# A change to a kernel

A Trainium2 kernel in Tile. Each change is traced through the code before it is run; then its result is given, and at the end why.

## The inputs

From the reference program:

~~~python
D_MODEL = 1024
BATCH = 1
SEQ = 512
DEPTH = 1
GRID_W = 64
CTX_LEN = 256
EPS = 1e-6
N_MOD = 6
MLA_V = 128
MLA_HEADS = D_MODEL // MLA_V
MLA_NOPE = 128
MLA_ROPE = 64
MLA_QK = MLA_NOPE + MLA_ROPE
MLA_Q_RANK = 3 * D_MODEL // 4
MLA_KV_RANK = D_MODEL // 4
MLA_WIDTH = MLA_HEADS * MLA_V
ROPE_BASE = 10000.0
Q_BLOCK = 128
HG_DK = 128
HG_HEADS = D_MODEL // HG_DK
HG_DV = D_MODEL // HG_HEADS
HG_FDIM = HG_HEADS * HG_DK
HG_WIDTH = HG_HEADS * HG_DV
HG_CHUNK = 64
N_EXPERTS = 32
TOP_K = 4
D_EXPERT = D_MODEL
SWIGLU_LIMIT = 7.0
SWIGLU_ALPHA = 1.702
MOE_BLOCK = 128
IN_SPLITS = (MLA_Q_RANK, MLA_KV_RANK + MLA_ROPE, HG_FDIM, HG_FDIM, HG_FDIM, HG_WIDTH, HG_WIDTH, D_MODEL, D_MODEL)
D_IN = MLA_Q_RANK + MLA_KV_RANK + MLA_ROPE + 3 * HG_FDIM + 2 * HG_WIDTH + 2 * D_MODEL
kernel_name = 'hybrid_mla_hgrn2_moe_diffusion_block'
_drawn_inputs = setup_inputs
def setup_inputs(seed: int = 0) -> dict:
    key = jax.random.key(seed)
    ks = jax.random.split(key, 24)
    f32 = jnp.float32
    nrm = lambda k, shape, scale: jax.random.normal(k, shape, f32) * scale
    gain = lambda k, shape: 1.0 + 0.02 * jax.random.normal(k, shape, f32)
    return {
        'x': nrm(ks[0], (BATCH, SEQ, D_MODEL), 1.0),
        'c': nrm(ks[1], (BATCH, D_MODEL), 1.0),
        'ctx': nrm(ks[2], (BATCH, CTX_LEN, D_MODEL), 1.0),
        'c_ctx': nrm(ks[3], (D_MODEL,), 1.0),
        'w_mod': nrm(ks[4], (DEPTH, D_MODEL, N_MOD * D_MODEL), 0.5 * D_MODEL ** -0.5),
        'b_mod': nrm(ks[5], (DEPTH, N_MOD * D_MODEL), 0.02),
        'norm_mix_g': gain(ks[6], (DEPTH, D_MODEL)),
        'w_in': nrm(ks[7], (DEPTH, D_MODEL, D_IN), D_MODEL ** -0.5),
        'mla_q_norm_g': gain(ks[8], (DEPTH, MLA_Q_RANK)),
        'w_q_b': nrm(ks[9], (DEPTH, MLA_Q_RANK, MLA_HEADS * MLA_QK), MLA_Q_RANK ** -0.5),
        'mla_kv_norm_g': gain(ks[10], (DEPTH, MLA_KV_RANK)),
        'w_kv_b': nrm(ks[11], (DEPTH, MLA_KV_RANK, MLA_HEADS * (MLA_NOPE + MLA_V)), MLA_KV_RANK ** -0.5),
        'hg_lb_logits': nrm(ks[12], (2, DEPTH + 1, HG_FDIM), 1.0),
        'hg_norm_g': gain(ks[13], (DEPTH, HG_DV)),
        'w_out': nrm(ks[14], (DEPTH, D_MODEL, D_MODEL), D_MODEL ** -0.5),
        'norm_ffn_g': gain(ks[15], (DEPTH, D_MODEL)),
        'w_router': nrm(ks[16], (DEPTH, D_MODEL, N_EXPERTS), D_MODEL ** -0.5),
        'b_router': nrm(ks[17], (DEPTH, N_EXPERTS), 0.01),
        'w_gate_up': nrm(ks[18], (DEPTH, N_EXPERTS, D_MODEL, 2 * D_EXPERT), D_MODEL ** -0.5),
        'b_gate_up': nrm(ks[19], (DEPTH, N_EXPERTS, 2 * D_EXPERT), 0.01),
        'w_down': nrm(ks[20], (DEPTH, N_EXPERTS, D_EXPERT, D_MODEL), D_EXPERT ** -0.5),
        'b_down': nrm(ks[21], (DEPTH, N_EXPERTS, D_MODEL), 0.01),
        'final_norm_g': gain(ks[22], (D_MODEL,)),
    }
def setup_inputs(seed=0):
    import zlib
    import numpy as np
    out = dict(_drawn_inputs(seed))
    spreads = {}
    factors = {'ctx': 4.152,
     'norm_mix_g': 7.195,
     'mla_q_norm_g': 8.0,
     'w_q_b': 2.748,
     'mla_kv_norm_g': 8.0,
     'hg_lb_logits': 4.328,
     'hg_norm_g': 8.0,
     'norm_ffn_g': 18.007,
     'b_router': 44.184,
     'b_gate_up': 64.0,
     'b_down': 200.0,
     'final_norm_g': 23.976}
    for name, (base, spread) in spreads.items():
        noise = np.random.default_rng([zlib.crc32(name.encode()), seed]).standard_normal(out[name].shape)
        drawn = base * np.exp(spread * noise) if base else spread * noise
        out[name] = jnp.asarray(drawn.astype(out[name].dtype))
    for name, factor in factors.items():
        out[name] = (out[name] * factor).astype(out[name].dtype)
    return out
~~~

## The kernel

This version passes the check below. Parts that the changes do not touch are left out, as marked.

~~~python
from collections import deque
from contextlib import ExitStack
import numpy as np
import concourse.bass as bass
import concourse.tile as tile
from concourse import mybir
from concourse.bass import ds
from concourse._compat import with_exitstack
F32 = mybir.dt.float32
F32R = mybir.dt.float32r
BF16 = mybir.dt.bfloat16
I32 = mybir.dt.int32
# ... lines 13 to 15 left out
OP = mybir.AluOpType
AX = mybir.AxisListType
PSUM = bass.MemoryType.PSUM
DRAM = bass.MemoryType.DRAM
D = 1024
S = 512
CT = 256
T = S + CT
NH = 8
NE = 32
KD = D // 128
EPS = 1e-6
QR = 768
BIG = float(1 << 20)
SCALE = 192 ** -0.5
C_CC, C_BM, C_GM, C_GQ, C_GKV, C_LB, C_HG = 0, 16, 64, 72, 78, 80, 112
N_COL = 113
# ... lines 33 to 38 stand in the diff
    a = t[:, 0, off:off + 1]
    ap = [list(a.ap[0])]
    if n // (2 * b) > 1:
        ap.append([2 * b, n // (2 * b)])
    ap.append([width + b, 2])
    if b > 1:
        ap.append([1, b])
# ... lines 46 to 50 left out
def tile_block(ctx: ExitStack, tc: tile.TileContext, x, xc, cols, w_mod, b_mod, w_in, w_q_b, w_kv_b,
               w_out, g_ffn, w_r, b_r, w_gu, b_gu, w_dn, b_dn, g_fin, cst, rope, msk, out):
    nc = tc.nc
    V, A, G, PE, SP = nc.vector, nc.scalar, nc.gpsimd, nc.tensor, nc.sync
    const = ctx.enter_context(tc.tile_pool(name="const", bufs=1))
    dram = ctx.enter_context(tc.tile_pool(name="dram", bufs=1, space=DRAM))
    ypool = ctx.enter_context(tc.tile_pool(name="ypool", bufs=18))
# ... lines 58 to 61 left out
    ident = cs[:, K_ID:K_ID + 128]
    ones = const.tile([128, 128], F32, name="ones")
    V.memset(ones, 1.0)
    epsc = const.tile([128, 1], F32, name="epsc")
    V.memset(epsc, EPS)
# ... lines 67 to 72 left out
    rt = ctx.enter_context(tc.tile_pool(name="rt", bufs=1))
# ... lines 74 to 85 left out
    def y2k(dt, nm):
        return ypool.tile([128, S], dt, name=nm, tag="y2k")
    def split(hi, lo, src):
        A.activation(hi, src, AF.Copy)
        V.tensor_tensor(lo, src, hi.bitcast(F32), OP.subtract)
# ... lines 91 to 96 stand in the diff
    hl = hpool.tile([128, KD, T], F32R, name="hl")
    rstack = ExitStack()
    partp = ctx.enter_context(tc.tile_pool(name="partp", bufs=6))
    rawp = rstack.enter_context(tc.tile_pool(name="rawp", bufs=5))
    def ring():
        return rawp.tile([128, D], F32, name="raw")
    def piece(dt=F32R):
        return partp.tile([128, D], dt, name="part")
    def hi_lo():
        return tuple(piece().rearrange("p (k c) -> p k c", k=KD) for _ in range(2))
    sc_c = const.tile([128, KD, 2], F32, name="sc_c")
    ccv = col[:, C_CC:C_CC + 16].rearrange("p (k w) -> p k w", w=2)
    A.activation(sc_c, ccv, AF.Sigmoid)
# ... lines 110 to 116 stand in the diff
            g, r = divmod(i, 8)
            which, kh_ = 1 - r // 4, r % 4
            t = ring().rearrange("p (k c) -> p k c", k=2)
            SP.dma_start(t, w_mod[kh_ * 256:(kh_ + 1) * 256, which * D + g * S:which * D + (g + 1) * S]
                         .rearrange("(k p) c -> p k c", p=128))
            wms.append(t)
        load_wm(0)
        load_wm(1)
        for i in range(6):
            t = pa.tile([128, D], F32, name="xt", bufs=4)
            src = x[i * 128:(i + 1) * 128] if i < 4 else xc[(i - 4) * 128:(i - 3) * 128]
            SP.dma_start(t, src)
            xts.append(t)
# ... lines 130 to 134 left out
        lm = pa.tile([128, 2, 1, NH], F32, name="lm")
        le = pa.tile([128, 2, 2, NH], F32, name="le")
        V.tensor_tensor(lm, lg[:, :, 0:1], lg[:, :, 1:2], OP.max)
        V.tensor_tensor(le, lg, lm.broadcast_to([128, 2, 2, NH]), OP.subtract)
        A.activation(le, le, AF.Exp)
# ... lines 140 to 143 left out
        ss = pa.tile([128, 6], F32, name="ss")
        rs = pa.tile([128, 6], F32, name="rs")
        xnT = pa.tile([128, KD, T], F32, name="xnT")
        for i in range(6):
            sq = pa.tile([128, D], BF16, name="sq")
# ... lines 149 to 155 stand in the diff
            if i % 2:
                A.activation(dst, p, AF.Copy)
            else:
                V.tensor_copy(dst, p)
        ac = pa.tile([128, KD, 2], F32, name="ac")
# ... lines 161 to 173 stand in the diff
                bm = col[:, C_BM + which * KD + 4 * g:C_BM + which * KD + 4 * g + 4]
                dst = (bc if which == 0 else ac)[:, sl]
                V.tensor_tensor(dst, pt, bm[:, :, None].broadcast_to([128, 4, 2]), OP.add)
                if which == 1:
                    gm = col[:, C_GM + 4 * g:C_GM + 4 * g + 4]
                    V.scalar_tensor_tensor(dst, dst, 1.0, gm[:, :, None].broadcast_to([128, 4, 2]),
                                           op0=OP.add, op1=OP.mult)
            for k in range(4 * g, 4 * g + 4):
                hf = pa.tile([128, T], F32, name="hf", bufs=2)
                for j, (a, b) in enumerate(((0, S), (S, T))):
# ... lines 184 to 186 left out
    HT = T // 2
    def halves(ps):
        return ps[:, :, :HT]
    def by_half(a):
        return a.rearrange("p (a b) -> p a b", a=2)
    def load_split(c0, width=128):
        raw = ring()[:, :KD * width].rearrange("p (k c) -> p k c", k=KD)
        SP.dma_start(raw, w_in[:, c0:c0 + width].rearrange("(k p) c -> p k c", p=128))
        hi, lo = hi_lo()
        for r in range(128 // width):
            rs_ = slice(r * width, (r + 1) * width)
            split(hi[:, :, rs_], lo[:, :, rs_], raw)
        return hi, lo
    def three(ps, parts, wh, wl, xh, xl, first, last):
        for n, (w, x) in enumerate(((wh, xh), (wh, xl), (wl, xh))):
            for j, (a, b) in enumerate(parts):
                PE.matmul(ps[:, j, :b - a], w, x[:, a:b], start=first and n == 0, stop=last and n == 2)
    ALL, LAT = ((0, HT), (HT, T)), ((0, S),)
    def project(ps, w, parts):
# ... lines 206 to 213 stand in the diff
        for c in range(4):
            V.tensor_copy(mk[:, :, c * 128:(c + 1) * 128], mkf[:, :896].rearrange("p (l t) -> p l t", l=7))
        def mod_row(j):
            acc = ring()
            for k in range(KD):
                raw = ring()
                SP.dma_start(raw, w_mod[k * 128:(k + 1) * 128, j * D:(j + 1) * D])
                if k == 0:
# ... lines 222 to 245 stand in the diff
                A.activation(by_half(s[kind]), full, AF.Sigmoid)
# ... lines 247 to 257 stand in the diff
                s["q"] = hg.tile([128, S], F32, name="q", bufs=2)
                V.scalar_tensor_tensor(s["q"], lat, 128 ** -0.5, t, op0=OP.mult, op1=OP.mult)
            elif kind == "g":
                t = hg.tile([128, S], F32, name="gt", bufs=2)
                A.activation(t, lat, AF.Sigmoid)
                s["G"] = hg.tile([128, S], F32, name="gate", bufs=2)
                V.scalar_tensor_tensor(s["G"], lat, col[:, C_HG:C_HG + 1], t, op0=OP.mult, op1=OP.mult)
            elif kind == "gh":
                t = hg.tile([128, S], F32, name="gt", bufs=2)
                A.activation(t, lat, AF.Sigmoid)
                V.tensor_tensor(s["G"], s["G"], t, OP.mult)
            else:
                yG[h] = y2k(F32, "yG")
                A.activation(yG[h], lat, AF.Sigmoid)
        def core(h):
            s = st[h]
            tt = hg.tile([128, 2, T], F32, name="tt1")
            for d, kind in enumerate("fb"):
                V.tensor_scalar(tt[:, d], s[kind], lbm[:, d, h:h + 1], lb[:, d, h:h + 1], op0=OP.mult, op1=OP.add)
            kk = hg.tile([128, 2, T], F32, name="kk")
            V.tensor_scalar(kk, tt, -1.0, 1.0, op0=OP.mult, op1=OP.add)
            ks = hg.tile([128, S], F32, name="kc", bufs=2)
            V.tensor_tensor(ks, kk[:, 0, :S], kk[:, 1, :S], OP.add)
            q = s["q"]
            qq = hg.tile([128, 2, S], F32, name="qq")
# ... lines 283 to 289 stand in the diff
            m = T
            for li in range(7):
# ... lines 292 to 352 stand in the diff
            V.reciprocal(s["r"], s["r"])
        def finish(h):
            s = st.pop(h)
# ... lines 356 to 381 stand in the diff
        ch = ml.tile([128, 2, T], F32R, name="ch")
        cl = ml.tile([128, 2, T], F32R, name="cl")
        krh = ml.tile([128, T], F32R, name="krh")
# ... lines 385 to 398 stand in the diff
                cut = by_half if len(parts) > 1 else (lambda a: a)
                raw = mq.tile([128, n, width], F32, name=nm)
# ... lines 401 to 408 stand in the diff
                    else:
# ... lines 410 to 420 stand in the diff
                    split(dst_h[:, j], dst_l[:, j], raw[:, j])
# ... lines 422 to 438 stand in the diff
                nope = aps.tile([128, 2, S], F32, name="sc")
                ropq = aps.tile([128, S], F32, name="acc")
                for kp in range(3):
                    raw = ring()
                    rv = raw[:, :768].rearrange("p (k h c) -> p k h c", k=2, h=2)
# ... lines 444 to 452 left out
                    for sl, acc in enumerate((nope[:, 0:1], nope[:, 1:2], ropq[:, None])):
                        for k in range(2):
                            kk_ = kp * 2 + k
                            three(acc, LAT, h4[:, k, sl], l4[:, k, sl], qh[:, kk_], ql[:, kk_], kk_ == 0, kk_ == 5)
                r = prs.setdefault(pr, {})
                r["qnh"] = mw.tile([128, 2, S], F32R, name="qnh")
                r["qnl"] = mw.tile([128, 2, S], F32R, name="qnl")
                split(r["qnh"], r["qnl"], nope)
# ... lines 461 to 467 stand in the diff
                for j in range(2):
                    own, other = slice(64 * j, 64 * j + 64), slice(64 - 64 * j, 128 - 64 * j)
                    SP.dma_start(qx[other], qr[own])
                    A.activation(r["qs"][own, j], qr[own], AF.Copy)
                    A.activation(r["qs"][other, j], qx[other], AF.Copy)
                    V.tensor_tensor(r["qrl"][own], qr[own], r["qs"][own, j].bitcast(F32), OP.subtract)
                hi, lo = kv_weights(pr, 0)
                r["kh"], r["kl"] = [], []
                for j in range(2):
                    ps = aps.tile([128, 2, S], F32, name="sc")
                    for k in range(2):
                        three(ps, ALL, hi[:, k, j], lo[:, k, j], ch[:, k], cl[:, k], k == 0, k == 1)
                    kh = mw.tile([128, T], F32R, name="kh", bufs=2)
                    kl = mw.tile([128, T], F32R, name="kl", bufs=2)
                    split(by_half(kh), by_half(kl), halves(ps))
                    r["kh"].append(kh)
                    r["kl"].append(kl)
            def kv_weights(pr, part):
                raw = ring()[:, :512].rearrange("p (k h c) -> p k h c", k=2, h=2)
                for k in range(2):
                    src = w_kv_b[k * 128:(k + 1) * 128, pr * 512:(pr + 1) * 512].rearrange("p (h c) -> p h c", h=2)
                    SP.dma_start(raw[:, k], src[:, :, part * 128:part * 128 + 128])
# ... lines 490 to 492 left out
            def pair_values(pr):
                hi, lo = kv_weights(pr, 1)
                r = prs.setdefault(pr, {})
                r["vh"] = mw.tile([128, 6, 2, 128], F32R, name="vh")
                r["vl"] = mw.tile([128, 6, 2, 128], F32R, name="vl")
                for tp in range(3):
                    ps = aps.tile([128, 2, 2, 128], F32, name="tp")
                    for t2 in range(2):
                        ts_ = slice((2 * tp + t2) * 128, (2 * tp + t2 + 1) * 128)
                        for k in range(2):
                            st_, en = k == 0, k == 1
                            PE.matmul(ps[:, t2], ch[:, k, ts_], hi[:, k], start=st_, stop=False)
                            PE.matmul(ps[:, t2], ch[:, k, ts_], lo[:, k], start=False, stop=False)
                            PE.matmul(ps[:, t2], cl[:, k, ts_], hi[:, k], start=False, stop=en)
                    split(r["vh"][:, 2 * tp:2 * tp + 2], r["vl"][:, 2 * tp:2 * tp + 2], ps)
            def scores(h):
                r = prs[h // 2]
                j = h % 2
                hs = slice(j * 64, (j + 1) * 64)
                P = []
                for qt in range(4):
                    qs = slice(qt * 128, (qt + 1) * 128)
                    ps = aps.tile([128, 2, S], F32, name="sc")
# ... lines 516 to 518 left out
                    for n, (lhs, rhs) in enumerate(terms):
                        for i, (a, e) in enumerate(ALL):
                            PE.matmul(ps[:, i, :HT], lhs, rhs[:, a:e], start=n == 0, stop=n == 4)
                    ps = halves(ps)
                    mx = mw.tile([128, 4], F32, name="mx", bufs=3)
                    V.tensor_reduce(out=mx[:, 0:1], in_=ps, axis=AX.XY, op=OP.max)
                    V.tensor_scalar(mx[:, 1:2], mx[:, 0:1], -SCALE, None, op0=OP.mult)
                    p = mw.tile([128, T], F32, name="P", bufs=8)
                    A.activation(by_half(p), ps, AF.Exp, scale=SCALE, bias=mx[:, 1:2], accum_out=mx[:, 2:3])
                    V.reciprocal(mx[:, 3:4], mx[:, 2:3])
                    V.tensor_scalar(p, p, mx[:, 3:4], None, op0=OP.mult)
                    P.append(p)
                return P
            def values(h, P):
                r = prs[h // 2]
                j = h % 2
                acc = aps.tile([128, S], F32, name="acc")
                for kt in range(6):
                    tp = aps.tile([128, S], F32, name="tp")
                    for qt in range(4):
                        PE.transpose(tp[:, qt * 128:(qt + 1) * 128], P[qt][:, kt * 128:(kt + 1) * 128], ident)
# ... lines 540 to 572 left out
    right = ctx.enter_context(tc.tile_pool(name="slr", bufs=1, side="right"))
# ... lines 574 to 576 left out
    bias_t = bpool.tile([128, 3, S], F32R, name="bias")
# ... lines 578 to 585 left out
        for part in (0, 2, 1):
# ... lines 587 to 593 left out
    def load_chunk(i, queue=SP):
        key, src = chunks[n_loaded[0]]
# ... lines 596 to 610 left out
        ps = pspool.tile([128, 512], F32, name=tag)
# ... lines 612 to 620 left out
    with tc.tile_pool(name="wo", bufs=2, side="right") as wo:
# ... lines 622 to 645 left out
        for j in range(3):
            raw = y2k(F32, "raw_b")
            src, n, c0 = (b_gu, 2 * D, j * D) if j < 2 else (b_dn, D, 0)
# ... lines 649 to 670 left out
        pb = aps.tile([128, 512], F32, name="acc")
# ... lines 672 to 675 left out
        def out_half(mix, t, n, k0=0, k1=KD):
            ts_, ns = slice(t * 128, (t + 1) * 128), slice(n * S, (n + 1) * S)
            for k in range(k0, k1):
                hi, lo = ws[k]
                PE.matmul(mix[:, n], yh[k][:, ts_], hi[:, ns], start=k == 0, stop=False)
                PE.matmul(mix[:, n], yh[k][:, ts_], lo[:, ns], start=False, stop=False)
                PE.matmul(mix[:, n], yl[k][:, ts_], hi[:, ns], start=False, stop=k == KD - 1)
        def residual(t, mix, st_, n):
            ns = slice(n * S, (n + 1) * S)
            x1, h2, sm, hT = st_
            V.tensor_tensor(h2[:, ns], mix[:, n], mrows[:, 0, ns], OP.mult)
            V.tensor_tensor(x1[:, ns], h2[:, ns], x1[:, ns], OP.add)
            A.activation(h2[:, ns], x1[:, ns], AF.Square, accum_out=sm[:, n:n + 1])
        def turn(st_, n):
            x1, h2, sm, hT = st_
            p = aps.tile([128, 4, 128], F32, name="tp")
            for k in range(4):
                PE.transpose(p[:, k], x1[:, (4 * n + k) * 128:(4 * n + k + 1) * 128], ident)
            return A.activation(hT[:, 4 * n:4 * n + 4], p, AF.Copy).ins
        def second_norm(t, st_):
            ts_ = slice(t * 128, (t + 1) * 128)
            x1, h2, sm, hT = st_
            G.tensor_tensor(sm[:, 0:1], sm[:, 0:1], sm[:, 1:2], OP.add)
            rstd_small(sm[:, 2:3], sm[:, 0:1], D, 1)
            V.scalar_tensor_tensor(h2, x1, sm[:, 2:3], mrows[:, 2], op0=OP.mult, op1=OP.mult)
            G.tensor_tensor(h2, h2, mrows[:, 1], OP.add)
            (A if t == 3 else SP).dma_start(h2d[ts_], h2)
        def route(t, st_):
            x1, h2, sm, hT = st_
            pl = aps.tile([128, 512], F32, name="acc")
            for k in range(KD):
                PE.matmul(pl[:, :NE], hT[:, k], wrt[:, k], start=k == 0, stop=k == KD - 1)
# ... lines 708 to 722 left out
        def rank(t, mx, oh, red, ixf):
            pr_ = aps.tile([128, 512], F32, name="acc")
            for t2 in range(t):
                PE.matmul(pr_[:, :NE], oneb, selb[:, t2], start=t2 == 0, stop=False)
# ... lines 727 to 731 left out
        def weights_of(t, st_, mx, oh, red, ixf):
            x1, h2, sm, hT = st_
# ... lines 734 to 736 left out
            A.activation(p4, mx[:, :4], AF.Exp, bias=sm[:, 3:4], accum_out=sm[:, 4:5])
# ... lines 738 to 745 left out
            V.tensor_copy(info[:, t, :, 5], red[:, 1])
            V.tensor_tensor(info[:, t, :, 6], red[:, 1], info[:, t, :, 5], OP.subtract)
        def state(t):
            return (xts[t], wo.tile([128, D], F32, name="h2"), wo.tile([128, 64], F32, name="sm"),
                    wo.tile([128, KD, 128], F32, name="hT", bufs=1))
# ... lines 751 to 770 stand in the diff
            with tc.high_priority():
                residual(t, mixes[t], sts[t], 1)
        for i in range(3):
            load_chunk(i)
# ... lines 775 to 780 left out
        with tc.high_priority():
            ps = aps.tile([128, 512], F32, name="acc")
# ... lines 783 to 789 left out
    astack.close()
    left = ctx.enter_context(tc.tile_pool(name="sll", bufs=1))
    for i in range(12, 16):
        pools[i] = left
    xgs = [piece(F32) for _ in range(2)]
    for xg in xgs:
        G.memset(xg, 0.0)
    yt = piece(F32)
    glus = [piece(F32).rearrange("p (a b) -> p a b", a=2) for _ in range(3)]
    n_glu = [0]
    free = deque((3, 4, 14, 15))
    def borrow(dt=F32):
        i = free.popleft()
        free.append(i)
        return buffer(i, dt)
    with tc.tile_pool(name="mo", bufs=2) as mo, tc.tile_pool(name="eps", bufs=2, space=PSUM) as eps:
        def overflow_blocks():
            pc = eps.tile([128, 4, 128], F32, name="tp").rearrange("p a b -> p (a b)")
# ... lines 808 to 815 left out
            le = borrow().rearrange("p a (b e) -> p a b e", e=NE)[:, :, :16]
# ... lines 817 to 828 left out
            h, l = y2k(F32R, nm + "h"), y2k(F32R, nm + "l")
            split(h, l, ps)
            return h.rearrange("p (k s) -> p k s", s=128), l.rearrange("p (k s) -> p k s", s=128)
        def gather(xg, idx):
            return G.indirect_dma_start(out=xg, out_offset=None, in_=h2d,
                                        in_offset=bass.IndirectOffsetOnAxis(ap=idx, axis=0),
                                        bounds_check=S - 1, oob_is_err=False).ins
        def scatter(ps, idx, pb):
            A.activation(yt, ps.rearrange("p a b -> p (a b)"), AF.Copy, scale=pb)
            store(yt, idx)
        def store(yt, idx):
            G.indirect_dma_start(out=pairs, out_offset=bass.IndirectOffsetOnAxis(ap=idx, axis=0),
                                 in_=yt, in_offset=None, bounds_check=4 * S - 1, oob_is_err=False)
        def inputs(xg):
            r = []
            for a in range(2):
                p = eps.tile([128, 4, 128], F32, name="tp")
                for k in range(4):
                    PE.transpose(p[:, k], xg[:, (4 * a + k) * 128:(4 * a + k + 1) * 128], ident)
                r.append(half_split(p.rearrange("p a b -> p (a b)"), "xT"))
            return r
        taken, parts = [], {}
        def split_chunk(key):
            i, raw = raws.pop(key)
# ... lines 853 to 855 left out
            free.append(i)
            parts[key] = hi, lo, mine
        def product(ps, key, xT):
            if key not in parts:
                split_chunk(key)
            hi, lo, mine = parts.pop(key)
            free.extend(taken)
            taken[:] = mine
            while n_loaded[0] < len(chunks) and len(free) > SPARE:
                load_chunk(free.popleft())
            for k in range(2):
                a, kk_ = divmod(2 * key[2] + k, 4)
                xh, xl = xT[a][0][:, kk_], xT[a][1][:, kk_]
                for n in range(2):
                    ns = slice(n * S, (n + 1) * S)
                    PE.matmul(ps[:, n], xh, hi[:, k, ns], start=key[2] + k == 0, stop=False)
                    PE.matmul(ps[:, n], xh, lo[:, k, ns], start=False, stop=False)
                for n in range(2):
                    ns = slice(n * S, (n + 1) * S)
                    PE.matmul(ps[:, n], xl, hi[:, k, ns], start=False, stop=False)
        def bias(ps, part, e):
            for n in range(2):
                rs_ = slice(64 * n, 64 * n + 64)
                PE.matmul(ps[:, n], sel[rs_, e:e + 1].to_broadcast([64, 128]), bias_t[rs_, part],
                          start=False, stop=True)
        def glu(ps):
# ... lines 882 to 886 left out
            A.activation(s_, g, AF.Sigmoid, scale=1.702)
# ... lines 888 to 890 left out
        def swiglu(ps):
            g = glu(ps)
            p = eps.tile([128, 4, 128], F32, name="tp")
            for k in range(4):
                PE.transpose(p[:, k], g[:, k * 128:(k + 1) * 128], ident)
# ... lines 896 to 899 left out
        def up(e, n):
# ... lines 901 to 903 left out
            bias(ps, n, e)
            aTs.setdefault(e, []).append(swiglu(ps))
        def down(e):
# ... lines 907 to 909 left out
            bias(ps, 2, e)
# ... lines 911 to 952 left out
        def pair_half(t, n, u, sm, rows, p, first):
            ns = slice(n * S, (n + 1) * S)
# ... lines 955 to 963 left out
        def finish_tile(t, u, rows, p, first):
# ... lines 965 to 970 left out
            (SP if t == 3 else A).dma_start(out[t * 128:(t + 1) * 128], u)
# ... lines 972 to 976 left out
        hold = [free.popleft() for _ in range(3)]
# ... lines 978 to 981 left out
        ps = down(NE - 1)
        A.activation(yt, ps.rearrange("p a b -> p (a b)"), AF.Copy, scale=prob[:, NE - 1:NE])
        for t in range(4):
            p = eps.tile([128, 2, S], F32, name="gu")
            for n in range(2):
                PE.matmul(p[:, n], oh[:, t], yt[:, n * S:(n + 1) * S], start=True, stop=False)
# ... lines 988 to 990 left out
        with tc.For_i(0, n_ov) as i:
# ... lines 992 to 999 left out
            ps = eps.tile([128, 4, 128], F32, name="tp").rearrange("p a b -> p (a b)")
# ... lines 1001 to 1003 left out
            pi = mo.tile([128, 1], I32, name="pi", bufs=1)
            pb = mo.tile([128, 1], F32, name="pb", bufs=1)
            slot_tables(mo, ps, 1, gi, pi, pb)
# ... lines 1007 to 1010 left out
            def transposed(src):
                h = y2k(F32, "oT")
                p = eps.tile([128, 4, 128], F32, name="tp").rearrange("p a b -> p (a b)")
                for k in range(4):
                    PE.transpose(p[:, k * 128:(k + 1) * 128], src[:, k * 128:(k + 1) * 128], ident)
                V.tensor_copy(h, p)
                return h.rearrange("p (k s) -> p k s", s=128)
            def layer(ps, part, xT, w):
                for n in range(2):
                    rs_ = slice(64 * n, 64 * n + 64)
                    PE.matmul(ps[:, n], selc[rs_], bias_t[rs_, part], start=True, stop=False)
                for c in range(4):
                    raw = borrow()
                    SP.dma_start(raw, w(c).rearrange("(k p) c -> p k c", p=128))
                    for k in range(2):
                        kk_ = 2 * c + k
                        for n in range(2):
                            PE.matmul(ps[:, n], xT[kk_ // 4][:, kk_ % 4], raw[:, k, n * S:(n + 1) * S],
                                      start=False, stop=kk_ == KD - 1)
            xT = [transposed(xg[:, a * S:(a + 1) * S]) for a in range(2)]
            aT = []
            for n in range(2):
                ps = eps.tile([128, 2, S], F32, name="gu")
                layer(ps, n, xT, lambda c: w_gu[ds(ev, 1), c * 256:(c + 1) * 256, n * D:(n + 1) * D]
                      .rearrange("e r c -> (e r) c"))
                aT.append(transposed(glu(ps)))
            ps = eps.tile([128, 2, S], F32, name="dn", bufs=1)
            layer(ps, 2, aT, lambda c: w_dn[ds(ev, 1), c * 256:(c + 1) * 256].rearrange("e r c -> (e r) c"))
            scatter(ps, pi, pb)
        with tc.For_i(0, n_any):
            store(yt, pidx[:, NE - 1:NE])
            rows = tail_rows()
            us = load_x1()
            for t in range(4):
                finish_tile(t, us[t], rows, eps.tile([128, 2, S], F32, name="gu"), True)
def _consts():
    p = np.arange(128)
# ... lines 1048 to 1061 left out
    for li in range(7):
        b = 1 << li
        same = (p[:, None] // (2 * b) == p[None, :] // (2 * b)) & (p[:, None] // b != p[None, :] // b)
        msk[:, li] = same
# ... lines 1066 to 1083 left out
def kernel(**inputs):
    import concourse.bacc as _bacc
    from concourse.bass_utils import run_bass_kernel_spmd as _run
# ... lines 1087 to 1089 left out
    for name, a in ins.items():
        arrays[f"in_{name}"] = a
        args.append(nc.dram_tensor(f"in_{name}", a.shape, mybir.dt.from_np(a.dtype), kind="ExternalInput").ap())
    args.append(nc.dram_tensor("out_0", (S, D), F32, kind="ExternalOutput").ap())
# ... lines 1094 to 1097 left out
~~~

## The check

Each version is built for the chip and then run in the instruction-level simulator with its race detector on. The run must end, and the outputs must be finite and agree with the reference within bounds. A version can fail by a data race, a semaphore race, a deadlock, NaN or inf, wrong values, a read of memory that it has not written, or a refusal by the build. The simulator fills memory that was never written with NaN and refuses most reads of bytes that still belong to an earlier tile. Tile gives a tile its slot at its first write; tiles of one tag take their slots in the order in which the code first writes them, while other ready work may be reordered; a deadlock over slots is found when the kernel is built.

## Change 1, to the kernel above

~~~diff
--- before.py
+++ after.py
@@ -33,6 +33,7 @@
 K_ID, K_PERM, K_TRI, K_IOTA = 0, 128, 256, 384
 N_CST = 512
 SPARE = 4
+GAP = 3.6
 OFF_KV, OFF_KR = 768, 1024
 OFF = {"q": 1088, "f": 2112, "b": 3136, "v": 4160, "g": 5184, "gm": 6208, "gh": 7232}
 def comb(t, width, b, n, off=0):
@@ -91,6 +92,14 @@
     def rstd_small(dst, ss, n, w):
         G.tensor_scalar(dst, ss, 1.0 / n, EPS, op0=OP.mult, op1=OP.add)
         G.tensor_tensor(dst, dst, neghalf[:, :w], OP.pow)
+    astack = ExitStack()
+    aps = astack.enter_context(tc.tile_pool(name="aps", bufs=2, space=PSUM))
+    def wide():
+        return aps.tile([128, 2, S], F32, name="sc")
+    def bank():
+        return aps.tile([128, S], F32, name="acc")
+    def blocks():
+        return aps.tile([128, 4, 128], F32, name="tp")
     hstack = ExitStack()
     hpool = hstack.enter_context(tc.tile_pool(name="hpool", bufs=1, side="right"))
     hh = hpool.tile([128, KD, T], F32R, name="hh")
@@ -110,7 +119,7 @@
     V.tensor_tensor(sc_c, sc_c, ccv, OP.mult)
     lb = const.tile([128, 2, NH], F32, name="lb")
     lbm = const.tile([128, 2, NH], F32, name="lbm")
-    with tc.tile_pool(name="pa", bufs=1) as pa, tc.tile_pool(name="pps", bufs=1, space=PSUM) as pps:
+    with tc.tile_pool(name="pa", bufs=1) as pa:
         xts = []
         wms = []
         def load_wm(i):
@@ -149,7 +158,7 @@
             A.activation(sq, xts[i], AF.Square, accum_out=ss[:, i:i + 1])
             rstd_small(rs[:, i:i + 1], ss[:, i:i + 1], D, 1)
             V.tensor_scalar(xts[i], xts[i], rs[:, i:i + 1], None, op0=OP.mult)
-            p = pps.tile([128, KD, 128], F32, name="xp", bufs=2)
+            p = wide().rearrange("p a (k t) -> p (a k) t", t=128)
             for k in range(KD):
                 PE.transpose(p[:, k], xts[i][:, k * 128:(k + 1) * 128], ident)
             dst = xnT[:, :, i * 128:(i + 1) * 128]
@@ -161,13 +170,13 @@
         bc = pa.tile([128, KD, 2], F32, name="bc")
         for g in range(2):
             for which in (1, 0):
-                pm = pps.tile([2, S], F32, name="pm", bufs=2)
+                pm = bank()[:2]
                 for k in range(KD):
                     w = wms[8 * g + 4 * (1 - which) + k // 2]
                     PE.matmul(pm, sc_c[:, k], w[:, k % 2], start=k == 0, stop=k == KD - 1)
                 mr = pa.tile([2, S], F32, name="mr", bufs=2)
                 A.activation(mr, pm, AF.Copy)
-                pt = pps.tile([128, 4, 2], F32, name="pt", bufs=2)
+                pt = blocks()[:, :, :2]
                 for j in range(4):
                     PE.transpose(pt[:, j], mr[:, j * 128:(j + 1) * 128], ident[:2, :2])
                 sl = slice(4 * g, 4 * g + 4)
@@ -206,8 +215,19 @@
         hi, lo = w
         for k in range(KD):
             three(ps, parts, hi[:, k], lo[:, k], hh[:, k], hl[:, k], k == 0, k == KD - 1)
+            yield 3 * sum(max(b - a, 384 // len(parts)) for a, b in parts) / 2400
+    def interleave(main, fill, gap, side=iter(())):
+        debt = 0
+        for _ in main:
+            next(side, None)
+            debt += gap
+            while debt > 0:
+                t = next(fill, None)
+                if t is None:
+                    break
+                debt -= t
     yA, yG = [None] * NH, [None] * NH
-    with tc.tile_pool(name="hg", bufs=1) as hg, tc.tile_pool(name="hps", bufs=2, space=PSUM) as hps:
+    with tc.tile_pool(name="hg", bufs=1) as hg:
         mk = hg.tile([128, 7, S], U8, name="mk")
         mkf = ring()
         SP.dma_start(mkf[:, :896], msk)
@@ -222,24 +242,32 @@
                     V.tensor_scalar(acc, raw, sc_c[:, 0, 0:1], None, op0=OP.mult)
                 else:
                     V.scalar_tensor_tensor(acc, raw, sc_c[:, k, 0:1], acc, op0=OP.mult, op1=OP.add)
+                yield
             row = ring()[:1]
             SP.dma_start(row, b_mod[j:j + 1])
             if j == 4:
                 gr = ring()[:1]
                 SP.dma_start(gr, g_ffn)
-            p = hps.tile([128, 2, S], F32, name="tr", bufs=1)
             for n in range(2):
-                PE.matmul(p[:1, n], ones[:, 0:1], acc[:, n * S:(n + 1) * S], start=True, stop=True)
-            V.tensor_tensor(row, row, p[:1].rearrange("p a b -> p (a b)"), OP.add)
+                ns = slice(n * S, (n + 1) * S)
+                p = blocks().rearrange("p a b -> p (a b)")
+                PE.matmul(p[:1], ones[:, 0:1], acc[:, ns], start=True, stop=True)
+                V.tensor_tensor(row[:, ns], row[:, ns], p[:1], OP.add)
             if j == 4:
                 V.scalar_tensor_tensor(row, row, 1.0, gr, op0=OP.add, op1=OP.mult)
             G.dma_start(mrow[j - 2:j - 1], row)
+            yield
         st = {}
-        def proj(h, kind):
-            w = load_split(OFF[kind] + h * 128)
-            ps = hps.tile([128, 2, S], F32, name="proj")
-            project(ps, w, ALL if kind in "fbv" else LAT)
-            full, lat = halves(ps), ps[:, 0]
+        def projections(jobs):
+            w = [load_split(OFF[kind] + h * 128) for h, kind in jobs[:1]]
+            for i, (h, kind) in enumerate(jobs):
+                if i + 1 < len(jobs):
+                    h2, kind2 = jobs[i + 1]
+                    w.append(load_split(OFF[kind2] + h2 * 128))
+                ps = wide()
+                yield from project(ps, w.pop(0), ALL if kind in "fbv" else LAT)
+                take(h, kind, halves(ps), ps[:, 0])
+        def take(h, kind, full, lat):
             s = st.setdefault(h, {})
             if kind in ("f", "b"):
                 s[kind] = hg.tile([128, T], F32, name="sg", bufs=3)
@@ -247,11 +275,12 @@
             elif kind == "v":
                 vT = hg.tile([128, T], F32, name="sg", bufs=3)
                 A.activation(by_half(vT), full, AF.Copy)
-                p = hps.tile([128, 8, 128], F32, name="tr", bufs=1)
-                for c in range(6):
-                    PE.transpose(p[:, c], vT[:, c * 128:(c + 1) * 128], ident)
                 s["v"] = hg.tile([128, 6, 128], F32, name="vv")
-                A.activation(s["v"], p[:, :6], AF.Copy)
+                for c0, c1 in ((0, 3), (3, 6)):
+                    p = blocks()
+                    for c in range(c0, c1):
+                        PE.transpose(p[:, c - c0], vT[:, c * 128:(c + 1) * 128], ident)
+                    A.activation(s["v"][:, c0:c1], p[:, :c1 - c0], AF.Copy)
             elif kind == "q":
                 t = hg.tile([128, S], F32, name="gt", bufs=2)
                 A.activation(t, lat, AF.Sigmoid)
@@ -283,7 +312,8 @@
             V.tensor_tensor(qq[:, 0], q, tt[:, 1, :S], OP.mult)
             V.tensor_tensor(qq[:, 1], q, tt[:, 0, :S], OP.mult)
             att = hg.tile([128, 4, 128], F32, name="att")
-            p = hps.tile([128, 4, 128], F32, name="lv")
+            yield
+            p = bank().rearrange("p (c t) -> p c t", c=4)
             for c in range(4):
                 PE.matmul(p[:, c], ks[:, c * 128:(c + 1) * 128], q[:, c * 128:(c + 1) * 128], start=True, stop=True)
             V.tensor_tensor(att, p, ident[:, None].broadcast_to([128, 4, 128]), OP.mult)
@@ -292,61 +322,67 @@
                 b = 1 << li
                 kc = hg.tile([128, S], F32, name="kc", bufs=2)
                 A.activation(kc, comb(kk, T, b, S), AF.Copy)
-                p = hps.tile([128, 4, 128], F32, name="lv")
+                yield
+                p = bank().rearrange("p (c t) -> p c t", c=4)
                 for c in range(4):
                     PE.matmul(p[:, c], kc[:, c * 128:(c + 1) * 128], comb(qq, S, b, 128, c * 128),
                               start=True, stop=True)
-                V.copy_predicated(att, mk[:, li].rearrange("p (c t) -> p c t", c=4), p)
                 kv_ = comb(kk, T, b, T)
                 mu = comb_mul(tt, m)
                 if b > 1:
                     mu = bass.AP(tensor=mu.tensor, offset=mu.offset, ap=[list(z) for z in mu.ap] + [[0, b]])
                 V.tensor_tensor(kv_, kv_, mu, OP.mult)
+                m //= 2
+                t2 = hg.tile([128, 2, m], F32, name=f"tt{2 * b}")
+                tv = tt.rearrange("p d (j e) -> p d j e", e=2)
+                V.tensor_tensor(t2, tv[:, :, :, 0], tv[:, :, :, 1], OP.mult)
                 nb = S // (2 * b)
                 for d in range(2):
                     qv = qq[:, d].rearrange("p (j e i) -> p j e i", e=2, i=b)[:, :, d]
                     fv = tt[:, 1 - d, :S // b].rearrange("p (j e) -> p j e", e=2)[:, :, 1 - d:2 - d]
                     V.tensor_tensor(qv, qv, fv.broadcast_to([128, nb, b]), OP.mult)
-                m //= 2
-                t2 = hg.tile([128, 2, m], F32, name=f"tt{2 * b}")
-                tv = tt.rearrange("p d (j e) -> p d j e", e=2)
-                V.tensor_tensor(t2, tv[:, :, :, 0], tv[:, :, :, 1], OP.mult)
+                V.copy_predicated(att, mk[:, li].rearrange("p (c t) -> p c t", c=4), p)
                 tt = t2
             V.tensor_scalar(kk[:, 0, S:S + 128], kk[:, 0, S:S + 128], tt[:, 0, 5:6], None, op0=OP.mult)
             V.tensor_scalar(kk[:, 1, S + 128:], kk[:, 1, S + 128:], tt[:, 1, 4:5], None, op0=OP.mult)
             order = ((4, 5, 0, 1, 2), (4, 5, 3, 2, 1))
-            kT = hg.tile([128, 2, 5, 128], F32, name="kT")
+            kT = hg.tile([128, 10, 128], F32, name="kT")
             v = s["v"]
             sN = hg.tile([128, 2, 4, 128], F32, name="sN")
+            yield
+            turns = [(d, c) for d in range(2) for c in order[d]]
+            for i in range(0, 10, 4):
+                p = blocks()
+                n = min(4, 10 - i)
+                for j, (d, c) in enumerate(turns[i:i + n]):
+                    PE.transpose(p[:, j], kk[:, d, c * 128:(c + 1) * 128], ident)
+                A.activation(kT[:, i:i + n], p[:, :n], AF.Copy)
+            yield
             for d in range(2):
-                p = hps.tile([128, 8, 128], F32, name="tr", bufs=1)
-                for j, c in enumerate(order[d]):
-                    PE.transpose(p[:, j], kk[:, d, c * 128:(c + 1) * 128], ident)
-                A.activation(kT[:, d], p[:, :5], AF.Copy)
-            dS = hps.tile([128, 2, 4, 128], F32, name="tr", bufs=1)
-            for d in range(2):
-                PE.matmul(dS[:, d, 0], kT[:, d, 0], v[:, 4], start=True, stop=False)
-                PE.matmul(dS[:, d, 0], kT[:, d, 1], v[:, 5], start=False, stop=True)
+                dS = blocks()
+                PE.matmul(dS[:, 0], kT[:, 5 * d], v[:, 4], start=True, stop=False)
+                PE.matmul(dS[:, 0], kT[:, 5 * d + 1], v[:, 5], start=False, stop=True)
                 for j in range(2, 5):
-                    PE.matmul(dS[:, d, j - 1], kT[:, d, j], v[:, order[d][j]], start=True, stop=True)
-            V.tensor_copy(sN[:, :, 0], dS[:, :, 0])
-            for j in range(3):
-                for d in range(2):
+                    PE.matmul(dS[:, j - 1], kT[:, 5 * d + j], v[:, order[d][j]], start=True, stop=True)
+                V.tensor_copy(sN[:, d, 0], dS[:, 0])
+                for j in range(3):
                     c = order[d][j + 2]
-                    V.scalar_tensor_tensor(sN[:, d, j + 1], sN[:, d, j], tt[:, d, c:c + 1], dS[:, d, j + 1],
+                    V.scalar_tensor_tensor(sN[:, d, j + 1], sN[:, d, j], tt[:, d, c:c + 1], dS[:, j + 1],
                                            op0=OP.mult, op1=OP.add)
-            o = hps.tile([128, 4, 128], F32, name="lv")
+            yield
+            of = bank()
+            o = of.rearrange("p (c t) -> p c t", c=4)
             for c in range(4):
                 cs_ = slice(c * 128, (c + 1) * 128)
                 PE.matmul(o[:, c], v[:, c], att[:, c], start=True, stop=False)
                 PE.matmul(o[:, c], sN[:, 0, c], qq[:, 1, cs_], start=False, stop=False)
                 PE.matmul(o[:, c], sN[:, 1, 3 - c], qq[:, 0, cs_], start=False, stop=True)
-            of = o.rearrange("p c t -> p (c t)")
             sq = hg.tile([128, S], F32, name="sq", bufs=2)
             A.activation(sq, of, AF.Square)
             s["o"] = hg.tile([128, S], F32, name="o")
             V.tensor_copy(s["o"], of)
-            p = hps.tile([128, 4, 128], F32, name="lv").rearrange("p c t -> p (c t)")
+            yield
+            p = bank()
             PE.matmul(p, ones, sq, start=True, stop=True)
             s["r"] = hg.tile([128, S], F32, name="sq", bufs=2)
             A.activation(s["r"], p, AF.Sqrt, scale=1.0 / 128, bias=epsc)
@@ -356,26 +392,29 @@
             yA[h] = y2k(F32, "yA")
             V.tensor_tensor(yA[h], s["o"], s["r"], OP.mult)
             V.tensor_tensor(yA[h], yA[h], s["G"], OP.mult)
+        kinds = ("f", "b", "v", "q", "g", "gh", "gm")
+        jobs = [[(h, kind) for kind in kinds] for h in range(NH)]
+        late = jobs[-1][4:]
+        del jobs[-1][4:]
+        for _ in projections(jobs[0]):
+            pass
+        side = iter(())
         for h in range(NH):
-            if h < NH - 1:
-                for kind in ("f", "b", "v", "q", "g", "gh", "gm"):
-                    proj(h, kind)
-                core(h)
-            else:
-                for kind in ("f", "b", "v", "q"):
-                    proj(h, kind)
-                core(h)
-                for kind in ("g", "gh", "gm"):
-                    proj(h, kind)
+            fill = projections(jobs[h + 1] if h + 1 < NH else late)
+            if 2 <= h <= 5:
+                side = mod_row(h)
+            interleave(core(h), fill, GAP if h + 1 < NH else GAP / 3, side)
+            for _ in fill:
+                next(side, None)
+            for _ in side:
+                pass
             finish(h)
             if 1 <= h <= 4:
-                mod_row(h + 1)
                 if h == 1:
                     zero = hg.tile([128, D], F32, name="tt1")
                     G.memset(zero, 0.0)
                 SP.dma_start(pairs[(h - 1) * S:h * S].rearrange("(n p) d -> p n d", p=128),
                              zero[:, None].broadcast_to([128, 4, D]))
-    astack = ExitStack()
     with tc.tile_pool(name="ml", bufs=1) as ml:
         qh = ml.tile([128, 6, S], F32R, name="qh")
         ql = ml.tile([128, 6, S], F32R, name="ql")
@@ -385,14 +424,14 @@
         krs = ml.tile([128, T], F32R, name="krs")
         rp = ml.tile([128, 2, S], F32, name="rp")
         SP.dma_start(rp, rope.rearrange("p (a s) -> p a s", a=2))
-        def rotate(dst, src, pool, pspool, tag):
-            p = pspool.tile([128, S], F32, name="tp", bufs=2)
+        def rotate(dst, src, pool, tag):
+            p = bank()
             PE.matmul(p, cs[:, K_PERM:K_PERM + 128], src, start=True, stop=True)
             t = pool.tile([128, T], F32, name=tag)[:, :S]
             V.tensor_tensor(t, p, rp[:, 1], OP.mult)
             V.tensor_tensor(dst, src, rp[:, 0], OP.mult)
             V.tensor_tensor(dst, dst, t, OP.add)
-        with tc.tile_pool(name="mq", bufs=1) as mq, tc.tile_pool(name="mps", bufs=2, space=PSUM) as mps:
+        with tc.tile_pool(name="mq", bufs=1) as mq:
             def normed(dst_h, dst_l, c0, n, parts, gcol, nm):
                 width = parts[-1][1]
                 view = lambda ps: halves(ps) if len(parts) > 1 else ps[:, 0]
@@ -401,8 +440,9 @@
                 acc = mq.tile([128, T], F32, name="sacc")[:, :width]
                 for j in range(n):
                     w = load_split(c0 + j * 128)
-                    ps = mps.tile([128, 2, S], F32, name="proj")
-                    project(ps, w, parts)
+                    ps = wide()
+                    for _ in project(ps, w, parts):
+                        pass
                     A.activation(cut(raw[:, j]), view(ps), AF.Copy)
                     if j == 0:
                         A.activation(cut(acc), view(ps), AF.Square)
@@ -410,11 +450,11 @@
                         sq = mq.tile([128, T], F32, name="sq")[:, :width]
                         A.activation(cut(sq), view(ps), AF.Square)
                         V.tensor_tensor(acc, acc, sq, OP.add)
-                sums = mps.tile([128, 2, S], F32, name="sums", bufs=1)
-                for j, (a, e) in enumerate(parts):
-                    PE.matmul(sums[:, j, :e - a], ones, acc[:, a:e], start=True, stop=True)
                 r = mq.tile([128, T], F32, name="sq")[:, :width]
-                A.activation(cut(r), view(sums), AF.Sqrt, scale=1.0 / (n * 128), bias=epsc)
+                for a, e in parts:
+                    sums = bank()[:, :e - a]
+                    PE.matmul(sums, ones, acc[:, a:e], start=True, stop=True)
+                    A.activation(r[:, a:e], sums, AF.Sqrt, scale=1.0 / (n * 128), bias=epsc)
                 V.reciprocal(r, r)
                 for j in range(n):
                     V.scalar_tensor_tensor(raw[:, j], raw[:, j], gcol[:, j:j + 1], r, op0=OP.mult, op1=OP.mult)
@@ -422,17 +462,17 @@
             normed(qh, ql, 0, 6, LAT, col[:, C_GQ:C_GQ + 6], "qraw")
             normed(ch, cl, OFF_KV, 2, ALL, col[:, C_GKV:C_GKV + 2], "craw")
             w = load_split(OFF_KR, 64)
-            ps = mps.tile([128, 2, S], F32, name="proj")
-            project(ps, w, ALL)
+            ps = wide()
+            for _ in project(ps, w, ALL):
+                pass
             kf = mq.tile([128, T], F32, name="kf")
             A.activation(by_half(kf), halves(ps), AF.Copy)
             kr = y2k(F32, "kr")
-            rotate(kr, kf[:, :S], mq, mps, "sq")
+            rotate(kr, kf[:, :S], mq, "sq")
             for a, e, src in ((0, S, kr), (S, T, kf[:, S:])):
                 split(krh[:, a:e], krs[:, a:e], src)
                 V.tensor_copy(krs[:64, a:e], krh[:64, a:e].bitcast(F32))
         hstack.close()
-        aps = astack.enter_context(tc.tile_pool(name="aps", bufs=2, space=PSUM))
         with tc.tile_pool(name="mw", bufs=1, side="right") as mw:
             prs = {}
             def queries_keys(pr):
@@ -461,7 +501,7 @@
                 qf = mw.tile([128, S], F32, name="qf")
                 A.activation(qf, ropq, AF.Copy)
                 qr = y2k(F32, "qr")
-                rotate(qr, qf, mw, aps, "rot")
+                rotate(qr, qf, mw, "rot")
                 qx = mw.tile([128, S], F32, name="qf")
                 r["qs"] = mw.tile([128, 2, S], F32R, name="qs")
                 r["qrl"] = mw.tile([128, S], F32R, name="qrl")
@@ -751,20 +791,25 @@
         sts, mixes = {}, {}
         for t in range(4):
             mixes[t] = aps.tile([128, 2, S], F32, name="sc")
-            out_half(mixes[t], t, 0)
+            if t == 0:
+                for k in range(KD):
+                    for n in range(2):
+                        out_half(mixes[t], t, n, k, k + 1)
+            else:
+                out_half(mixes[t], t, 0)
             if t:
                 turn(sts[t - 1], 1)
                 second_norm(t - 1, sts[t - 1])
                 SP.dma_start(x1d[(t - 1) * 128:t * 128], sts[t - 1][0])
             if t in (1, 2):
                 load_x(t + 1)
-            out_half(mixes[t], t, 1, 0, 4)
             if t:
+                out_half(mixes[t], t, 1, 0, 4)
                 r = route(t - 1, sts[t - 1])
             sts[t] = state(t)
             residual(t, mixes[t], sts[t], 0)
-            out_half(mixes[t], t, 1, 4)
             if t:
+                out_half(mixes[t], t, 1, 4)
                 rank(t - 1, *r)
                 weights_of(t - 1, sts[t - 1], *r)
             turn(sts[t], 0)
~~~

### Trace

1. The diff in order.
 - `GAP = 3.6` is a host number.
 - PSUM pool `aps` opens early, with `wide()` (tag sc), `bank()` (acc) and `blocks()` (tp), bufs=2 each.
 - Opening phase: `pps` goes; xp, pm and pt become sc, acc and tp.
 - `project` becomes a generator; `interleave` is new; `hps` goes.
 - `mod_row` yields, and its sum takes two tp tiles.
 - `proj` becomes `projections` plus `take`; the v branch uses two tp tiles.
 - `core` yields, takes acc and tp tiles, moves `copy_predicated` and the `t2` product, and reshapes kT to [128,10,128].
 - The head loop interleaves `core(h)` with the projections of head h+1.
 - `rotate` and `normed` use acc and sc; the late opening of `aps` goes.
 - The output projection reorders `out_half` for t = 0.

2. PSUM space. sc is 2 x 512 x 4 = 4096 bytes, two banks, times 2 = 4 banks. acc is 1 bank times 2, and tp 1 bank times 2. The total is 8 of 8 banks, and pps, hps and mps are gone. `astack` closes after `hstack`, but the latter holds SBUF on the right side. The space closes.

3. Opening views. `wide().rearrange("p a (k t) -> p (a k) t", t=128)` has strides 512 and 128 with k = 4, which merge into eight blocks, four per bank. `bank()[:2]` is [2,512] for `pm`. `blocks()[:, :, :2]` is [128,4,2], and each of its four columns pairs is written by a transpose before the add reads it. All are fp32. These close.

4. Is any generator left undriven? `normed` and the kr path run `for _ in project(...)`, and `projections` uses `yield from`. Each head drains `fill` and `side` before `finish(h)`. For head 7, `late` is g, gh, gm, so `s["G"]` exists before `finish(7)`. It closes.

5. Can an open accumulation group be disturbed by interleaving? `project` accumulates in its own sc banks, while `core` starts groups in acc and tp. The Trainium skill's PSUM page confines a first matmul's clearing to its own bank and quadrants. In `dS`, block 0 is finished by its second matmul before block 1 starts. It closes.

6. kT indices. `turns` has 10 entries, with i = 0, 4, 8 and n = 4, 4, 2. Direction d, entry j lands at 5d + j, as the reads `kT[:, 5 * d + j]` expect. The last index is 9. The moved products in `core` still run before `tt = t2`, the qq factor reads the old `tt`, and `p` was computed before qq changes. Values hold.

7. The projections' SBUF tags now need a lifetime check, since head h+1 is written while head h is read. sg has bufs=3: f and b of head h are read into `tt` before the first yield, and vT is read in `take`. q has bufs=2 and gate bufs=2, enough for two heads. The pieces hold two weight pairs, 4 of 6. These close. The tag left is `s["v"] = hg.tile([128, 6, 128], F32, name="vv")`, with no bufs, in `tc.tile_pool(name="hg", bufs=1)`: one slot.

8. Does head 1's v come, in code order, before head 0's last read of v? A full projection step yields 3 x (384 + 384) / 2400 = 0.96, eight steps give 7.68, and f, b, v give 23.04 over 24 steps. `take(1, "v")` runs when step 25 is requested. Each main yield adds 3.6. At yield 1, four steps (3.84) pass; at yield 4 the budget is 14.4, fifteen steps; at yield 6 it is 21.6, reached by step 23 (22.08). At yield 7 it is 25.2; step 24 gives 23.04, debt remains, and step 25 is requested, so `take` for v runs. Yield 1 stands before the diagonal matmuls and yields 2 to 8 belong to li = 0 to 6, so yield 7 is li = 5. The reads `v[:, 4]`, `v[:, 5]`, `v[:, order[d][j]]` and `v[:, c]` follow yields 10 and 11. Head 1's tile is therefore first written, in code order, before head 0's tile has its last reads.

9. Could reordering resolve that? The write `A.activation(s["v"][:, c0:c1], p[:, :c1 - c0], AF.Copy)` for head 1 needs the single vv slot, freed only when every accessor of head 0's v is done. Those matmuls could go first if everything they need were free, so their needs are listed next.

10. tp slots. `take(1, "v")` calls `blocks()` twice, for (0, 3) and (3, 6). Both tiles are filled by transposes of vT, which wait for nothing in vv. Both are freed only by the two copies into head 1's v, which wait for the vv slot. The tp count is 2, so both slots are held. `core(0)` next does `p = blocks()` for i = 0 of `turns`, a tp tile later in code order, so it waits for one of the two. kT is copied from it, and `PE.matmul(dS[:, 0], kT[:, 5 * d], v[:, 4], ...)` needs kT and is a reader of head 0's v.

11. The circle: head 1's copies wait for head 0's v to be released; the release waits for the dS and o matmuls; these wait for kT; kT waits for a tp slot; the tp slots wait for head 1's copies. Tiles of tag tp take their slots in code order, so the kT tile cannot overtake the two v tiles. No engine order or priority breaks it. It arises at h = 0, before any `mod_row`.

12. Remaining places. `zero` in tag tt1 is held until its DMA at h = 4 while `core(2)` wants tt1, but those DMAs need only `zero` and can go ahead. In `mod_row`, ring holds acc, row and at j = 4 gr, three of five. `rotate` takes acc after `ropq` was copied to qf, two slots. In `normed`, each `sums` is read before the third acc is wanted. For t = 0, `out_half` by k keeps start on k = 0 and n selects the bank, with `yh[k]` finished in the same order. These close.

13. Weighing: the values, PSUM views and space hold. The one finding is the slot circle of vv (1 slot) and tp (2 slots), fixed by the code order at the first interleaved head and present on every schedule. It should surface as the build allocates slots, before any simulated run. The forecast is a deadlock.

Verdict before the run: it deadlocks (chance of passing: 4 in 100).

### Result

The version deadlocked.

~~~text
DeadlockException: Deadlock detected!
Tile tt1_1685 (needed by I-1686, InstMemset from kernel.py::415) is waiting for a slot of tag 'tt1' (without tag= or offset=, a tile's tag is its name) of pool 'hg' (bufs=1); all of that tag's slots are held by tt1_1193.
Tile kk_1196 (needed by I-1197, InstTensorScalarPtr from kernel.py::307) is waiting for a slot of tag 'kk' (without tag= or offset=, a tile's tag is its name) of pool 'hg' (bufs=1); all of that tag's slots are held by kk_704.
Tile vv_962 (needed by I-967, InstActivation from kernel.py::283) is waiting for a slot of tag 'vv' (without tag= or offset=, a tile's tag is its name) of pool 'hg' (bufs=1); all of that tag's slots are held by vv_559.
Tile qq_1200 (needed by I-1201, InstTensorTensor from kernel.py::312) is waiting for a slot of tag 'qq' (without tag= or offset=, a tile's tag is its name) of pool 'hg' (bufs=1); all of that tag's slots are held by qq_708.
Tile tt128_1532 (needed by I-1533, InstTensorTensor from kernel.py::338) is waiting for a slot of tag 'tt128' (without tag= or offset=, a tile's tag is its name) of pool 'hg' (bufs=1); all of that tag's slots are held by tt128_1040.
Tile tp_1064 (needed by I-1065, InstMatmult from kernel.py::358) is waiting for a slot of tag 'tp' (without tag= or offset=, a tile's tag is its name) of pool 'aps' (bufs=2); all of that tag's slots are held by tp_963, tp_968.
Tile gate_1577 (needed by I-1578, InstTensorScalarPtr from kernel.py::293) is waiting for a slot of tag 'gate' (without tag= or offset=, a tile's tag is its name) of pool 'hg' (bufs=2); all of that tag's slots are held by gate_1085, gate_638.
Tile sc_1715 (needed by I-1716, InstMatmult from kernel.py::212) is waiting for a slot of tag 'sc' (without tag= or offset=, a tile's tag is its name) of pool 'aps' (bufs=2); all of that tag's slots are held by sc_1519, sc_1633.
[cut]
~~~

## Trying a fix

Step 11 found this circle: vv_962 waits for vv_559, and tp_1064 (likely kT's) waits for tp_963 and tp_968, head 1's v tiles. The repair must write v after the previous head's last reads; transposing vT at `core`'s start does so without another SBUF slot.

~~~diff
--- before.py
+++ after.py
@@ -274,12 +274,6 @@
                 A.activation(by_half(s[kind]), full, AF.Sigmoid)
             elif kind == "v":
-                vT = hg.tile([128, T], F32, name="sg", bufs=3)
-                A.activation(by_half(vT), full, AF.Copy)
-                s["v"] = hg.tile([128, 6, 128], F32, name="vv")
-                for c0, c1 in ((0, 3), (3, 6)):
-                    p = blocks()
-                    for c in range(c0, c1):
-                        PE.transpose(p[:, c - c0], vT[:, c * 128:(c + 1) * 128], ident)
-                    A.activation(s["v"][:, c0:c1], p[:, :c1 - c0], AF.Copy)
+                s["vT"] = hg.tile([128, T], F32, name="sg", bufs=3)
+                A.activation(by_half(s["vT"]), full, AF.Copy)
             elif kind == "q":
                 t = hg.tile([128, S], F32, name="gt", bufs=2)
@@ -301,4 +295,10 @@
         def core(h):
             s = st[h]
+            s["v"] = hg.tile([128, 6, 128], F32, name="vv")
+            for c0, c1 in ((0, 3), (3, 6)):
+                p = blocks()
+                for c in range(c0, c1):
+                    PE.transpose(p[:, c - c0], s["vT"][:, c * 128:(c + 1) * 128], ident)
+                A.activation(s["v"][:, c0:c1], p[:, :c1 - c0], AF.Copy)
             tt = hg.tile([128, 2, T], F32, name="tt1")
             for d, kind in enumerate("fb"):
~~~

Head h+1's vv is now first written after `core(h)` has issued its last v read, so its two tp tiles depend on earlier code only. vT occupies sg longer, but f, b and vT of head h are all read before the first yield, ahead of head h+1's writes: three slots suffice. Space does not grow. The remaining risk is a second fault that the build stopped short of, such as `zero` in tt1; its DMAs need only `zero`. A pass is likely. Chance of passing: 85 in 100.

The patched version passed the check.

The run confirms that the circle is gone and that the check finds no second fault behind it; the patched version was not run on a chip. The patch cures the fault, giving up one overlap: the next head's v transposes and their copies into `s["v"]` are no longer issued among `core(h)`'s yields, while the projection and its copy into vT still are. "The repair must write v after the previous head's last reads" is too strong: letting the v copies finish without the held slot would also break the circle.

## Why change 1 failed

The rule that decides the case is that tiles of one tag are first written in code order, as the section on the check states. A later tile therefore cannot pass two earlier ones that still hold their slots. In the kernel before the change, `core(h)` ended before the next head's `proj`, so every read of v preceded the next write of v in code order.

On a chip. The build stops while the instructions are being ordered, so no program exists and nothing reaches a chip.

The trace in hindsight. The forecast was right, and by the real cause. Steps 8 to 11 decided it and hold: the count in step 8 puts `take` for v at li = 5, ahead of `kT`, and the message shows the holders that steps 10 and 11 foresaw. Its line 358, counted in the diff, is the transpose into kT's `tp` tile. The result settles step 9's question: no reordering freed the slots. Step 12's "`yh[k]` finished in the same order" rests on left-out lines. The patched version passed, so neither that place nor `zero` in tag tt1 deadlocks.

To carry over. When a change interleaves the next iteration's producer with the current consumer, check each tag whose slots cannot hold the tiles of both iterations at once. Then check whether the producer, stuck on such a tag, leaves the consumer no slot of another tag that it needs before its last read.
